# A change to a kernel

A Trainium2 kernel in Tile for eight cores. Each change is traced through the code before it is run; then its result is given, and at the end why.

## The inputs

From the reference program:

~~~python
D_MODEL = 2048
BATCH = 1
SEQ = 1024
DEPTH = 1
CHUNK = 64
MIX_WIDTH = D_MODEL
ATT_WIDTH = MIX_WIDTH // 2
HG_WIDTH = MIX_WIDTH - ATT_WIDTH
ATT_HEAD_DIM = 128
ATT_HEADS = ATT_WIDTH // ATT_HEAD_DIM
ATT_LEFT_CHUNKS = 8
ATT_BAND = ATT_LEFT_CHUNKS + 1
MAX_REL = 128
HG_EXPAND = 128
HG_HEADS = HG_WIDTH // HG_EXPAND
HG_KDIM = HG_EXPAND
HG_FDIM = HG_HEADS * HG_KDIM
HG_VDIM = HG_WIDTH // HG_HEADS
IN_SPLITS = (ATT_WIDTH, ATT_WIDTH, ATT_WIDTH, ATT_WIDTH, HG_FDIM, HG_FDIM, HG_WIDTH, HG_WIDTH)
IN_COLS = sum(IN_SPLITS)
EPS = 1e-6
kernel_name = "hymba_chunkattn_hgrn2_adaln_block"
_drawn_inputs = setup_float32
def setup_float32(seed: int = 0) -> dict:
    key = jax.random.key(0)
    ks = jax.random.split(key, 16)
    D = D_MODEL
    f32 = jnp.float32
    nrm = lambda k, s: jax.random.normal(k, s, f32)
    return {
        "x": nrm(ks[0], (BATCH, SEQ, D)),
        "c": nrm(ks[1], (BATCH, D)),
        "norm_g": 1.0 + 0.1 * nrm(ks[2], (DEPTH, D)),
        "w_ada": nrm(ks[3], (DEPTH, D, 3 * D)) * D ** -0.5,
        "b_ada": 0.01 * nrm(ks[4], (DEPTH, 3 * D)),
        "w_in": nrm(ks[5], (DEPTH, D, IN_COLS)) * D ** -0.5,
        "q_norm_g": 1.0 + 0.1 * nrm(ks[6], (DEPTH, ATT_HEAD_DIM)),
        "k_norm_g": 1.0 + 0.1 * nrm(ks[7], (DEPTH, ATT_HEAD_DIM)),
        "rel_bias": 0.5 * nrm(ks[8], (DEPTH, ATT_HEADS, 2 * MAX_REL + 1)),
        "lower_bounds": nrm(ks[9], (DEPTH + 1, HG_FDIM)),
        "hg_norm_g": 1.0 + 0.1 * nrm(ks[10], (DEPTH, HG_VDIM)),
        "w_out": nrm(ks[11], (DEPTH, MIX_WIDTH, D)) * MIX_WIDTH ** -0.5,
    }
def setup_float32(seed=0):
    import zlib
    import numpy as np
    out = dict(_drawn_inputs(seed))
    spreads = {}
    factors = {'b_ada': 5.985, 'q_norm_g': 8.0, 'k_norm_g': 8.0, 'rel_bias': 3.522, 'lower_bounds': 2.916}
    for name, (base, spread) in spreads.items():
        noise = np.random.default_rng([zlib.crc32(name.encode()), seed]).standard_normal(out[name].shape)
        drawn = base * np.exp(spread * noise) if base else spread * noise
        out[name] = __import__('jax').numpy.asarray(drawn.astype(out[name].dtype))
    for name, factor in factors.items():
        out[name] = (out[name] * factor).astype(out[name].dtype)
    return out
def setup_inputs():
    return {k: jnp.asarray(v).astype(jnp.bfloat16) for k, v in setup_float32(0).items()}
~~~

## The kernel

This version passes the check below.

~~~python
import numpy as np
from concourse import bass, mybir
from concourse.libnrt import PhysicalAddress, get_dma_mask_from_physical, logical_to_physical_core_id
AF = mybir.ActivationFunctionType
ALU = mybir.AluOpType
BF = mybir.dt.bfloat16
F32 = mybir.dt.float32
U8 = mybir.dt.uint8
ALLC = ("core_a", "core_b", "hbm")
EPS = 1e-6
NEG = -1.0e30
PIECES = (1, 1, 2, 2, 2, 2, 2, 2, 2)
KS = 10
HT = 512
WARM0, WARM1, WARM = 7, 5, 2
OUT_GROUPS = ((0, 2), (2, 2), (4, 2), (6, 1), (7, 1))
def input_shard_spec():
    return {"rel_bias": (None, ALLC, None), "lower_bounds": (None, ALLC), "w_ada": (None, ALLC, None), "c": (None, ALLC)}
def _level_masks():
    m = np.zeros((128, 5, 2 * HT // 4), np.uint8)
    s = np.arange(128)[:, None]
    for l in range(5):
        h = 1 << l
        t = np.array([c for c in range(128) if (c // h) % 2 == 1])[None, :]
        ok = (s // (2 * h) == t // (2 * h)) & ((s // h) % 2 == 0)
        m[:, l] = np.tile(ok.astype(np.uint8), (1, 4))
    return m.reshape(128, 5 * 256)
def kernel(tc, ins, outs):
    import ml_dtypes
    nc = tc.nc
    out = outs[0]
    x = ins["x"][0]
    w_in = ins["w_in"][0]
    w_ada = ins["w_ada"][0]
    w_out = ins["w_out"][0]
    groups = [list(range(8))]
    SYNC = mybir.DependencyInfo(mybir.DependencyClass.Sync, mybir.DependencyReason.DATA)
    mask_dram = nc.inline_tensor(_level_masks(), name="lvl_masks")
    ident_dram = nc.inline_tensor(np.eye(128).astype(ml_dtypes.bfloat16), name="ident_c")
    fscr = nc.dram_tensor("bias_scr", [768], BF, kind="Internal")
    ET = mybir.EngineType
    def dep(inst, on, kind=SYNC):
        tc.add_manual_dep(inst.ins, on.ins.name, kind, reason="load behind this instruction")
    def store(cc, g, dst, src, t0, n):
        flat = dst[:].rearrange("p r n c -> p r (n c)")
        for arm in tc.SwitchCoreId([ET.Pool, ET.SP], n=256):
            rank, node = arm.logical % 8, arm.node_id_4
            base = arm.logical - rank
            phys = [logical_to_physical_core_id(base + r, node) for r in range(8)]
            to = PhysicalAddress.from_phys(phys[0], node_id=node)
            masks = [get_dma_mask_from_physical(p, phys[0]) for p in phys]
            if rank:
                inc = masks[rank].bit_count()
                cc.remote_dma(flat[:, rank], src[:].rearrange("p n c -> p (n c)"), remote_sem=cc.sems[g], local_sem=cc.sems[-1], pid=to.pnc, routing_id=to.rid, dma_engine_mask=masks[rank])
                if g == len(OUT_GROUPS) - 1:
                    cc.wait_inc(cc.sems[-1], len(OUT_GROUPS) * inc, acquire_for_writing=[src[:]], block_collective=True)
            else:
                cc.wait_entry_barrier(synchronizes=[flat])
                cc.wait_inc(cc.sems[g], sum(m.bit_count() for m in masks[1:]), acquire=[flat])
                view = out[0].rearrange("(t p) (r c) -> p r t c", p=128, r=8)[:, :, t0:t0 + n, :]
                nc.sync.dma_start(out=view[:, 0], in_=src[:])
                for u in range(n):
                    nc.sync.dma_start(out=view[:, 1:8, u], in_=dst[:, 1:8, u])
    with (
        tc.sbuf_pool(name="const", bufs=1) as cp,
        tc.sbuf_pool(name="big", bufs=1) as bp,
        tc.psum_pool(name="pj", bufs=3, reuse_waits="tile") as pjp,
        tc.psum_pool(name="pw", bufs=3, reuse_waits="tile") as pwp,
        tc.psum_pool(name="psc", bufs=1, reuse_waits="tile") as psc,
    ):
        def pj(shape, dt=F32):
            return pjp.tile(shape, dt, name="pj", tag="pj")
        def pw(shape, dt=F32):
            return pwp.tile(shape, dt, name="pw", tag="pw")
        hpool = tc.sbuf_pool(name="hpool", bufs=1, side="right")
        hp = hpool.__enter__()
        spool = tc.sbuf_pool(name="start", bufs=1)
        sp = spool.__enter__()
        pid = nc.sync.partition_id()
        pidv = nc.vector.partition_id()
        modg = [bp.tile([128, 8, 16], F32, name=f"modg{j}") for j in range(3)]
        hg = [hp.tile([128, 8, n, 128], BF, name=f"hg{i}") for i, n in enumerate(PIECES)]
        mixh = [bp.tile([128, 8, HT], BF, name=f"mixh{s}") for s in range(2)]
        mixa = [bp.tile([128, 8, HT], BF, name=f"mixa{s}") for s in range(2)]
        NP = len(PIECES)
        x_sb = sp.tile([128, 2048], BF, name="x_sb")
        xn = sp.tile([128, 16, 128], BF, name="xn")
        prm = cp.tile([66, 128], BF, name="prm")
        prm2 = cp.tile([5, 128], BF, name="prm2")
        ident = cp.tile([128, 128], BF, name="ident")
        rb = cp.tile([1, 257], BF, name="rb")
        wm = [sp.tile([128, 2, 2048], BF, name=f"wm{j}") for j in range(2)]
        ws = sp.tile([128, 3, KS, 128], BF, name="ws")
        w_sb = bp.tile([128, 6, 16, 128], BF, name="w_sb")
        w_vi = bp.tile([128, 16, 2, 128], BF, name="w_vi")
        masks = cp.tile([128, 5, 256], U8, name="masks")
        wg = bp.tile([128, 2, 2048], BF, name="wg")
        wo = bp.tile([128, 16, 256], BF, name="wo")
        xr = bp.tile([128, 8, 256], BF, name="xr")
        wav = w_ada.rearrange("(k p) (j c) -> p k j c", p=128, j=3)
        wiv = w_in.rearrange("(k p) (j r s) -> p k j r s", p=128, j=8, r=8)
        TS = {5: 0, 4: 1, 1: 2, 0: 3, 3: 4, 7: 5}
        PA = (5, 4, 1)
        KT = [(hg[i], u) for i, n in enumerate(PIECES) for u in range(n)]
        def load_w(j, k0, k1):
            ks = slice(k0, k1)
            dst = w_vi[:, ks, 0 if j == 2 else 1, :] if j in (2, 6) else w_sb[:, TS[j], ks, :]
            return nc.sync.dma_start(out=dst, in_=wiv[:, ks, j, bass.ds(pid, 1), :].rearrange("p k r s -> p k (r s)"))
        def rhs(k, s):
            t, u = KT[k]
            return t[:, 4 * s:4 * s + 4, u, :]
        def lhs(k, r):
            t, u = KT[k]
            return t[:, r, u, :]
        with tc.collective(
            replica_groups=groups,
            shared_outs=[t[:] for t in (*modg[:2], *hg)],
            sems=2 + NP,
        ) as cc:
            sems = list(cc.sems)
            def gather(dst, src, pat, on=None):
                sem = sems.pop()
                inc = cc.remote_dma_broadcast_einops(dst, src, remote_sem=sem, repeat=pat)
                trig = cc.last_trigger
                if on is not None:
                    dep(trig, on)
                cc.wait_inc(sem, inc, acquire=[dst])
                return trig
            start = tc.manual_schedule(engines={ET.PE, ET.DVE, ET.Activation, ET.SP, ET.Pool})
            start.__enter__()
            nc.scalar.preload_act_table_set("exp_and_others")
            nc.scalar.dma_start(out=prm[0:2, :], in_=ins["c"].rearrange("o (a p) -> (o a) p", p=128))
            nc.scalar.dma_start(out=ident[:], in_=ident_dram[:, :])
            nc.scalar.dma_start(out=prm[2:50, :], in_=ins["b_ada"].rearrange("o (a p) -> (o a) p", p=128))
            nc.scalar.dma_start(out=prm[50:66, :], in_=ins["norm_g"].rearrange("o (a p) -> (o a) p", p=128))
            for i in range(2):
                nc.sync.dma_start(out=x_sb[:, i * 1024:(i + 1) * 1024], in_=x[bass.ds(pid * 128, 128), i * 1024:(i + 1) * 1024])
            nc.sync.dma_start(out=wm[1][:, :, 0:1024], in_=wav[:, :, 1, 0:1024])
            nc.sync.dma_start(out=wm[1][:, :, 1024:1536], in_=wav[:, :, 1, 1024:1536])
            nc.sync.dma_start(out=wm[1][:, :, 1536:2048], in_=wav[:, :, 1, 1536:2048])
            for j in PA:
                load_w(j, 0, 2)
            nc.sync.dma_start(out=rb[:], in_=ins["rel_bias"].rearrange("o h n -> (o h) n"))
            warm = sp.tile([128, HT], BF, name="warm")
            nc.vector.memset(warm[:], 0.0)
            ones = cp.tile([128, 128], BF, name="ones")
            nc.vector.memset(ones[:], 1.0)
            epst = cp.tile([128, 1], F32, name="epst")
            nc.vector.memset(epst[:], EPS)
            onef = cp.tile([128, 1], F32, name="onef")
            nc.vector.memset(onef[:], 1.0)
            mhalf = cp.tile([128, 1], F32, name="mhalf")
            nc.vector.memset(mhalf[:], -0.5)
            xt = [pw([128, 4, 128]) for _ in range(3)]
            xt.append(pj([128, 4, 128]))
            sct = psc.tile([128, 1024], F32, name="sc")
            misc = sct[:, 0:512]
            pprm = misc[:, 256:320].bitcast(BF)
            for i in range(WARM0):
                nc.tensor.matmul(sct[:, 512:1024], lhsT=warm[:, 0:128], rhs=warm[:], start=True, stop=True)
            nc.tensor.transpose(pprm[:, 0:66], prm[0:66, :], ident[0:66, 0:66])
            for i in range(WARM1):
                nc.tensor.matmul(sct[:, 512:1024], lhsT=warm[:, 0:128], rhs=warm[:], start=True, stop=True)
            prT = cp.tile([128, 66], F32, name="prT")
            nc.vector.tensor_copy(prT[:], pprm[:, 0:66])
            def mod_gemv(w, pm, fs, first=True, last=True):
                for f in fs:
                    for k in range(2):
                        nc.tensor.matmul(pm[:, f:f + 1], lhsT=w[:, k, f * 128:(f + 1) * 128], rhs=cact[:, k:k + 1], start=(first and f == fs[0] and k == 0), stop=(last and f == fs[-1] and k == 1))
            def mod_send(pm, j):
                m = cp.tile([128, 16], F32, name=f"msend{j}")
                return m, nc.vector.scalar_tensor_tensor(m[:], pm, 0.5, b8[:, 16 * j:16 * j + 16], op0=ALU.mult, op1=ALU.add)
            def mod_sum(j):
                m = cp.tile([128, 16], F32, name=f"mod{j}")
                nc.vector.tensor_reduce(out=m[:], in_=modg[j][:].rearrange("p r f -> p f r"), axis=mybir.AxisListType.X, op=ALU.add)
                return m
            xsq = sp.tile([128, 2048], BF, name="xsq")
            ssx = cp.tile([128, 3], F32, name="ssx")
            nc.scalar.activation(xsq[:, 0:1024], x_sb[:, 0:1024], AF.Square, scale=float(2048 ** -0.5), accum_out=ssx[:, 0:1])
            nc.vector.tensor_tensor_reduce(out=xsq[:, 1024:1536], in0=x_sb[:, 1024:1536], in1=x_sb[:, 1024:1536], scale=1.0 / 2048, scalar=EPS, op0=ALU.mult, op1=ALU.add, accum_out=ssx[:, 1:2])
            nc.scalar.activation(xsq[:, 1536:2048], x_sb[:, 1536:2048], AF.Square, scale=float(2048 ** -0.5), accum_out=ssx[:, 2:3])
            thc = cp.tile([128, 2], F32, name="thc")
            nc.scalar.activation(thc[:], prT[:, 0:2], AF.Tanh, scale=0.5)
            cact = cp.tile([128, 2], BF, name="cact")
            b8 = cp.tile([128, 48], F32, name="b8")
            nc.vector.tensor_scalar(b8[:], prT[:, 2:50], 0.125, None, op0=ALU.mult)
            nc.vector.tensor_scalar(b8[:, 16:32], b8[:, 16:32], 0.125, None, op0=ALU.add)
            rsx = cp.tile([128, 1], F32, name="rsx")
            nc.vector.scalar_tensor_tensor(rsx[:], ssx[:, 0:1], ssx[:, 1:2], ssx[:, 2:3], op0=ALU.add, op1=ALU.add)
            nc.vector.scalar_tensor_tensor(cact[:], thc[:], 1.0, prT[:, 0:2], op0=ALU.add, op1=ALU.mult)
            nc.gpsimd.tensor_tensor(rsx[:], rsx[:], mhalf[:], op=ALU.pow)
            dhi = cp.tile([128, 128], BF, name="dhi")
            dlo = cp.tile([128, 128], BF, name="dlo")
            nc.vector.tensor_scalar(dhi[:], ident[:], rsx[:], None, op0=ALU.mult)
            nc.vector.scalar_tensor_tensor(dlo[:], ident[:], rsx[:], dhi[:], op0=ALU.mult, op1=ALU.subtract)
            def turn(a0, a1):
                for a in range(a0, a1):
                    for i, d in enumerate((dhi, dlo)):
                        nc.tensor.matmul(xt[a % 4][:, a // 4, :], lhsT=x_sb[:, a * 128:(a + 1) * 128], rhs=d[:], start=(i == 0), stop=(i == 1))
            def evac(a, n=1):
                src = xt[a % 4][:, a // 4:a // 4 + n, :]
                dst = xn[:, a:a + 4 * n - 3:4, :]
                if a % 2 == 0:
                    nc.vector.tensor_copy(dst, src)
                else:
                    nc.scalar.copy(dst, src)
            pm1 = misc[:, 0:16]
            mod_gemv(wm[1], pm1, range(4, 16), last=False)
            mod_gemv(wm[1], pm1, range(0, 4), first=False)
            msend, msend_i = mod_send(pm1, 1)
            turn(0, 4)
            for a in range(4):
                evac(a)
            piece0 = [sum(PIECES[:i]) for i in range(NP + 1)]
            def send_x(i, on=None):
                return gather(hg[i][:], xn[:, piece0[i]:piece0[i + 1], :], "R p a t -> S p R a t", on)
            gather(modg[1][:], msend[:], "R p f -> S p R f")
            send_x(0)
            send_x(1)
            send_x(2)
            frow = cp.tile([1, 768], BF, name="frow")
            brev = sp.tile([128, 640], BF, name="brev")
            bias = cp.tile([128, 640], BF, name="bias")
            turn(4, 16)
            for a in (5, 7):
                evac(a, 3)
            nc.scalar.activation(frow[:, 0:256], rb[:, 1:257], AF.Copy, scale=-1.0)
            nc.scalar.activation(frow[:, 256:768], rb[:, 256:257].to_broadcast([1, 512]), AF.Copy, scale=-1.0)
            for i, (k0, k1) in enumerate(((2, 4), (4, 6))):
                for j in PA:
                    ld = load_w(j, k0, k1)
                    if i == 0 and j == PA[0]:
                        dep(ld, msend_i)
            for i in range(WARM):
                nc.tensor.matmul(misc[:], lhsT=warm[:, 0:128], rhs=warm[:], start=True, stop=True)
            sc_ = mod_sum(1)
            nc.vector.tensor_tensor(sc_[:], sc_[:], prT[:, 50:66], op=ALU.mult)
            def scale_w(k0, k1):
                for k in range(k0, k1):
                    nc.vector.tensor_scalar(ws[:, :, k, :], w_sb[:, 0:3, k, :], sc_[:, k:k + 1], None, op0=ALU.mult)
            scale_w(0, 2)
            for a in (4, 6):
                evac(a, 3)
            scale_w(2, 6)
            pf = [pj([128, HT]) for _ in range(2)]
            pq = [pj([128, HT]), pw([128, HT])]
            pk = [pw([128, HT]) for _ in range(2)]
            PAD = ((5, pf), (4, pq), (1, pk))
            bcol = cp.tile([128, 3], F32, name="bcol")
            bhalf = cp.tile([128, 2], F32, name="bhalf")
            def modulate(k):
                t, u = KT[k]
                v = t[:, :, u, :]
                if k not in (11, 13, 15):
                    nc.vector.tensor_scalar(v, v, sc_[:, k:k + 1], sh_[:, k:k + 1], op0=ALU.mult, op1=ALU.add)
                else:
                    nc.scalar.activation(v, v, AF.Identity, bias=sh_[:, k:k + 1], scale=sc_[:, k:k + 1])
            def mm_k(i, k):
                j, dst = PAD[i]
                w = ws[:, i, k, :] if k < KS else w_sb[:, i, k, :]
                return [nc.tensor.matmul(dst[s][:], lhsT=w, rhs=rhs(k, s), start=(k == 0), stop=(k == 15)) for s in range(2)]
            def after(insts, on):
                dep(insts[0], on)
            LATE = 14
            for k in range(LATE):
                M = mm_k(0, k)[0]
                for i in (1, 2):
                    mm_k(i, k)
                if k == 0:
                    send_x(3, M)
                    after([load_w(j, 6, 8) for j in PA], M)
                    nc.sync.dma_start(out=fscr[:].unsqueeze(0), in_=frow[:])
                    scale_w(6, 8)
                if k == 1:
                    send_x(4, M)
                    dep(nc.sync.dma_start(out=wm[0][:, :, 0:1024], in_=wav[:, :, 0, 0:1024]), M)
                    nc.sync.dma_start(out=wm[0][:, :, 1024:2048], in_=wav[:, :, 0, 1024:2048])
                if k == 2:
                    after([load_w(j, 8, 10) for j in PA], M)
                    scale_w(8, KS)
                if k == 3:
                    send_x(5, M)
                    after([load_w(j, 10, 12) for j in PA], M)
                if k == 5:
                    send_x(6, M)
                if k == 6:
                    pm0 = misc[:, 16:32]
                    mod_gemv(wm[0], pm0, range(16))
                    msend0, msend0_i = mod_send(pm0, 0)
                    after([load_w(j, 12, 14) for j in PA], msend0_i)
                    gather(modg[0][:], msend0[:], "R p f -> S p R f")
                if k == 7:
                    send_x(7, M)
                    after([load_w(j, 14, 16) for j in PA], M)
                    dep(nc.sync.dma_start(out=prm2[3:5, :], in_=ins["lower_bounds"][:, :]), M)
                    nc.sync.dma_start(out=prm2[0:1, :], in_=ins["q_norm_g"][:, :])
                    nc.sync.dma_start(out=prm2[1:2, :], in_=ins["k_norm_g"][:, :])
                    nc.sync.dma_start(out=prm2[2:3, :], in_=ins["hg_norm_g"][:, :])
                    nc.sync.dma_start(out=brev[:], in_=bass.AP(fscr, 0, [[1, 128], [1, 640]]))
                if k == KS - 1:
                    last_x = send_x(8, M)
                    for k0 in (0, 8):
                        for j in (2, 6):
                            ld = load_w(j, k0, k0 + 8)
                            if k0 == 0 and j == 2:
                                dep(ld, M)
                    nc.gpsimd.tensor_copy(bias[:], brev[:, ::-1])
                    nc.gpsimd.memset(bias[64:128, 0:64], -NEG)
                    nc.gpsimd.memset(bias[0:64, 576:640], -NEG)
                    sh_ = mod_sum(0)
                    shb = cp.tile([128, 16], BF, name="shb")
                    nc.vector.tensor_copy(shb[:], sh_[:])
                    for a in range(KS, 12):
                        modulate(a)
                    for a in range(KS):
                        modulate(a)
                if k == KS:
                    for i in range(3):
                        for a in range(KS):
                            nc.tensor.matmul(misc[:, 32 + i:33 + i], lhsT=w_sb[:, i, a, :], rhs=shb[:, a:a + 1], start=(i == 0 and a == 0), stop=(i == 2 and a == KS - 1))
                    nc.vector.tensor_copy(bcol[:], misc[:, 32:35])
                    nc.vector.tensor_scalar(bhalf[:], bcol[:, 0:2], 0.5, None, op0=ALU.mult)
                if k in (11, 13):
                    for a in (k + 1, k + 2):
                        modulate(a)
                if k == 11:
                    pp2 = misc[:, 384:392].bitcast(BF)
                    nc.tensor.transpose(pp2[:, 0:5], prm2[0:5, :], ident[0:5, 0:5])
            dep(nc.sync.dma_start(out=masks[:], in_=mask_dram[:, :].rearrange("p (l f) -> p l f", l=5)), M)
            for j in (0, 7, 3):
                for k0 in (0, 8):
                    load_w(j, k0, k0 + 8)
                if j == 0:
                    nc.sync.dma_start(out=wg[:], in_=wav[:, :, 2, :])
            nc.sync.dma_start(out=wo[:], in_=w_out.rearrange("(k p) (r c) -> p k r c", p=128, r=8)[:, :, bass.ds(pid, 1), :].rearrange("p k r c -> p k (r c)"))
            nc.sync.dma_start(out=xr[:], in_=x.rearrange("(tb p) (r c) -> p tb r c", p=128, r=8)[:, :, bass.ds(pid, 1), :].rearrange("p tb r c -> p tb (r c)"))
            for i in range(3):
                for k in range(LATE, 16):
                    mm_k(i, k)
            prT2 = cp.tile([128, 5], F32, name="prT2")
            nc.vector.tensor_copy(prT2[:], pp2[:, 0:5])
            qgf = cp.tile([128, 1], F32, name="qgf")
            nc.vector.tensor_scalar(qgf[:], prT2[:, 0:1], -float(128 ** -0.5), None, op0=ALU.mult)
            kgf = prT2[:, 1:2]
            ogf = cp.tile([128, 1], F32, name="ogf")
            nc.vector.tensor_scalar(ogf[:], prT2[:, 2:3], 0.5, None, op0=ALU.mult)
            lbt = cp.tile([128, 4], F32, name="lbt")
            nc.vector.tensor_tensor(lbt[:, 0:1], prT2[:, 3:4], prT2[:, 4:5], op=ALU.subtract)
            nc.scalar.activation(lbt[:, 0:1], lbt[:, 0:1], AF.Tanh, scale=0.5)
            nc.vector.tensor_scalar(lbt[:, 1:2], lbt[:, 0:1], -0.25, 0.25, op0=ALU.mult, op1=ALU.add)
            nc.vector.tensor_scalar(lbt[:, 2:3], lbt[:, 0:1], 0.25, 0.75, op0=ALU.mult, op1=ALU.add)
            nc.vector.tensor_scalar(lbt[:, 3:4], lbt[:, 1:2], 0.5, None, op0=ALU.mult)
            lbn = cp.tile([128, 1], F32, name="lbn")
            nc.vector.tensor_scalar(lbn[:], lbt[:, 1:2], -0.5, None, op0=ALU.mult)
            start.__exit__(None, None, None)
        with tc.collective(
            replica_groups=groups,
            shared_outs=[t[:] for t in (modg[2], *mixh, *mixa)],
            sems=5,
        ) as cc:
            sems = list(cc.sems)
            order = tc.manual_schedule(engines={ET.PE})
            order.__enter__()
            spool.__exit__(None, None, None)
            wpool = tc.sbuf_pool(name="work", bufs=2, reuse_waits="tile")
            wp = wpool.__enter__()
            def g4(t, h):
                return t[:].rearrange("p (m w h) -> p m w h", w=2, h=h)
            H = []
            for s in range(2):
                t2 = wp.tile([128, HT], F32, name="t2", tag="t2")
                nc.scalar.activation(t2[:], pf[s][:], AF.Tanh, bias=bhalf[:, 0:1], scale=0.5)
                P = wp.tile([128, HT], F32, name="P")
                nc.vector.tensor_scalar(P[:], t2[:], lbt[:, 1:2], lbt[:, 2:3], op0=ALU.mult, op1=ALU.add)
                kk = wp.tile([128, HT], F32, name="kk")
                nc.vector.tensor_scalar(kk[:], t2[:], lbn[:], lbt[:, 3:4], op0=ALU.mult, op1=ALU.add)
                kb = wp.tile([128, HT], BF, name="kb")
                nc.scalar.copy(kb[:], kk[:])
                Sf = wp.tile([128, HT], F32, name="Sf", tag="Sf")
                nc.gpsimd.memset(Sf[:], 1.0)
                H.append(dict(P=P, kk=kk, kb=kb, Sf=Sf))
            for s in range(2):
                t1 = wp.tile([128, HT], F32, name="t1", tag="t1")
                gate_last = nc.scalar.activation(t1[:], pq[s][:], AF.Tanh, bias=bhalf[:, 1:2], scale=0.5)
                q = wp.tile([128, HT], F32, name="q")
                nc.vector.tensor_scalar(q[:], pq[s][:], bcol[:, 1:2], None, op0=ALU.add)
                nc.vector.scalar_tensor_tensor(q[:], t1[:], 1.0, q[:], op0=ALU.add, op1=ALU.mult)
                qb = wp.tile([128, HT], BF, name="qb")
                nc.scalar.copy(qb[:], q[:])
                H[s].update(q=q, qb=qb, At=wp.tile([128, 4, 128], BF, name="At"))
            kraw = [wp.tile([128, HT], F32, name="kraw", tag="att") for s in range(2)]
            for s in range(2):
                nc.scalar.activation(kraw[s][:], pk[s][:], AF.Identity, bias=bcol[:, 2:3])
            pool_last = []
            def diag(s):
                d = H[s]
                G = pw([128, 4, 128])
                for c in range(4):
                    nc.tensor.matmul(G[:, c, :], lhsT=d["kb"][:, c * 128:(c + 1) * 128], rhs=d["qb"][:, c * 128:(c + 1) * 128], start=True, stop=True)
                nc.vector.tensor_tensor(d["At"][:], G[:], ident[:].unsqueeze(1).to_broadcast([128, 4, 128]), op=ALU.mult)
            def level(s, l):
                d = H[s]
                q, P, kk, At, Sf = d["q"], d["P"], d["kk"], d["At"], d["Sf"]
                h = 1 << l
                m = HT // (2 * h)
                X = wp.tile([128, HT], BF, name="X", bufs=3)
                nc.gpsimd.tensor_tensor(g4(X, h)[:, :, 0, :], g4(kk, h)[:, :, 0, :], g4(Sf, h)[:, :, 0, :], op=ALU.mult)
                nc.vector.tensor_tensor(g4(X, h)[:, :, 1, :], g4(q, h)[:, :, 1, :], g4(P, h)[:, :, 1, :], op=ALU.mult)
                nc.gpsimd.tensor_tensor(g4(Sf, h)[:, :, 0, :], g4(Sf, h)[:, :, 0, :], g4(P, h)[:, :, 1, h - 1:h].to_broadcast([128, m, h]), op=ALU.mult)
                nc.vector.tensor_tensor(g4(P, h)[:, :, 1, :], g4(P, h)[:, :, 1, :], g4(P, h)[:, :, 0, h - 1:h].to_broadcast([128, m, h]), op=ALU.mult)
                G = pw([128, 4, 64])
                for c in range(4):
                    cs = slice(c * 64 // h, (c + 1) * 64 // h)
                    nc.tensor.matmul(G[:, c, :], lhsT=X[:, c * 128:(c + 1) * 128], rhs=g4(X, h)[:, cs, 1, :], start=True, stop=True)
                if l < 5:
                    nc.vector.copy_predicated(
                        At[:].rearrange("p c t -> p (c t)").rearrange("p (m w h) -> p m w h", w=2, h=h)[:, :, 1, :],
                        masks[:, l, :].rearrange("p (m h) -> p m h", h=h),
                        G[:].rearrange("p c t -> p (c t)").rearrange("p (m h) -> p m h", h=h))
                else:
                    for j in range(64 // h):
                        b0 = 2 * h * j
                        nc.scalar.copy(At[b0:b0 + h, :, b0 + h:b0 + 2 * h], G[b0:b0 + h, :, j * h:(j + 1) * h])
            def finish(s):
                d = H[s]
                d["qP"] = qP = wp.tile([128, HT], BF, name="qP")
                nc.vector.tensor_tensor(qP[:], d["q"][:], d["P"][:], op=ALU.mult)
                kS = wp.tile([128, HT], BF, name="kS")
                pool_last.append(nc.gpsimd.tensor_tensor(kS[:], d["kk"][:], d["Sf"][:], op=ALU.mult))
                pks = pw([128, 4, 128], BF)
                for c in range(4):
                    nc.tensor.transpose(pks[:, c, :], kS[:, c * 128:(c + 1) * 128], ident[:])
                d["kST"] = kST = wp.tile([128, 4, 128], BF, name="kST")
                nc.scalar.copy(kST[:], pks[:])
            vi = bp.tile([128, 8, 2, 128], BF, name="vi")
            def state(s):
                d = H[s]
                pd = pw([128, 4, 128])
                for c in range(4):
                    nc.tensor.matmul(pd[:, c, :], lhsT=d["kST"][:, c, :], rhs=vi[:, 4 * s + c, 1, :], start=True, stop=True)
                S = wp.tile([128, 4, 128], F32, name="S", tag="Sf")
                d["S"], d["Sb"] = S, wp.tile([128, 4, 128], BF, name="Sb")
                prev = H[0]["S"][:, 3, :] if s else None
                for c in range(4):
                    if prev is None:
                        nc.vector.tensor_copy(S[:, c, :], pd[:, c, :])
                    else:
                        nc.vector.scalar_tensor_tensor(S[:, c, :], prev, d["P"][:, c * 128 + 127:c * 128 + 128], pd[:, c, :], op0=ALU.mult, op1=ALU.add)
                    prev = S[:, c, :]
                nc.gpsimd.tensor_copy(d["Sb"][:], S[:])
            def sumsq(src):
                sq = wp.tile([128, HT], BF, name="sq")
                nc.scalar.activation(sq[:], src, AF.Square)
                return sq
            norm_last = []
            def rstd(sq):
                p = pw([128, HT])
                nc.tensor.matmul(p[:], lhsT=ones[:], rhs=sq[:], start=True, stop=True)
                r = wp.tile([128, HT], F32, name="r")
                nc.scalar.activation(r[:], p[:], AF.Ln, bias=epst[:], scale=1.0 / 128)
                norm_last.append(nc.scalar.activation(r[:], r[:], AF.Exp, scale=-0.5))
                return r
            def hg_out(s):
                d = H[s]
                po = pw([128, 4, 128])
                for c in range(4):
                    inter = d["Sb"][:, c - 1, :] if c else (H[0]["Sb"][:, 3, :] if s else None)
                    nc.tensor.matmul(po[:, c, :], lhsT=vi[:, 4 * s + c, 1, :], rhs=d["At"][:, c, :], start=True, stop=inter is None)
                    if inter is not None:
                        nc.tensor.matmul(po[:, c, :], lhsT=inter, rhs=d["qP"][:, c * 128:(c + 1) * 128], start=False, stop=True)
                d["po"] = po[:].rearrange("p c t -> p (c t)")
                d["sq"] = sumsq(d["po"])
            def hg_norm(s):
                d = H[s]
                r = rstd(d["sq"])
                d["on"] = on = wp.tile([128, HT], F32, name="on")
                nc.vector.scalar_tensor_tensor(on[:], d["po"], ogf[:], r[:], op0=ALU.mult, op1=ALU.mult)
            kT = bp.tile([128, 2, HT], BF, name="kT")
            qT = bp.tile([128, 2, HT], BF, name="qT")
            kTf = kT[:].rearrange("p s t -> p (s t)")
            att = []
            A = [dict() for _ in range(8)]
            def scores(i_):
                d, (s, c) = A[i_], divmod(i_, 4)
                j0 = max(0, i_ - 4)
                nk = i_ + 1 - j0
                W = nk * 128
                d["j0"], d["nk"] = j0, nk
                sc = psc.tile([128, 1024], F32, name="sc")
                lq = qT[:, s, c * 128:(c + 1) * 128]
                nc.tensor.matmul(sc[:, 0:min(W, 512)], lhsT=lq, rhs=kTf[:, j0 * 128:j0 * 128 + min(W, 512)], start=True, stop=True)
                if W > 512:
                    nc.tensor.matmul(sc[:, 512:W], lhsT=lq, rhs=kTf[:, j0 * 128 + 512:j0 * 128 + W], start=True, stop=True)
                sb = wp.tile([128, 640], F32, name="sb")
                mx = wp.tile([128, 1], F32, name="mx")
                nc.vector.tensor_tensor_reduce(out=sb[:, 0:W], in0=sc[:, 0:W], in1=bias[:, 640 - W:640], scale=1.0, scalar=3.0e38, op0=ALU.add, op1=ALU.min, accum_out=mx[:])
                d["Pm"] = Pm = wp.tile([128, 640], BF, name="Pm", tag="Pm", bufs=3)
                sm = wp.tile([128, 1], F32, name="sm")
                nc.scalar.activation(Pm[:, 0:W], sb[:, 0:W], AF.Exp, scale=-1.0, bias=mx[:], accum_out=sm[:])
                nc.vector.reciprocal(sm[:], sm[:])
                nc.vector.tensor_scalar(Pm[:, 0:W], Pm[:, 0:W], sm[:], None, op0=ALU.mult)
            def probsT(i_):
                d = A[i_]
                nk = d["nk"]
                pt = pw([128, 5, 128], BF)
                for j in range(nk):
                    nc.tensor.transpose(pt[:, j, :], d["Pm"][:, j * 128:(j + 1) * 128], ident[:])
                d["PT"] = PT = wp.tile([128, 5, 128], BF, name="PT")
                if i_ % 2:
                    nc.vector.tensor_copy(PT[:, 0:nk, :], pt[:, 0:nk, :])
                else:
                    nc.scalar.copy(PT[:, 0:nk, :], pt[:, 0:nk, :])
            def values(i_):
                d, (s, c) = A[i_], divmod(i_, 4)
                if c == 0:
                    att.append(wp.tile([128, 4, 128], F32, name="att", tag="att"))
                pa = pw([128, 128])
                for j in range(d["nk"]):
                    nc.tensor.matmul(pa[:], lhsT=vi[:, d["j0"] + j, 0, :], rhs=d["PT"][:, j, :], start=(j == 0), stop=(j == d["nk"] - 1))
                nc.scalar.copy(att[s][:, c, :], pa[:])
            plan = []
            def pump():
                for f in (plan.pop(0) if plan else ()):
                    f()
            def proj(j, s):
                p = pj([128, HT])
                for k in range(16):
                    nc.tensor.matmul(p[:], lhsT=w_sb[:, TS[j], k, :], rhs=rhs(k, s), start=(k == 0), stop=(k == 15))
                    if k % 4 == 3:
                        pump()
                return p
            def preload_ln():
                with tc.issue_after(gate_last.ins):
                    nc.scalar.preload_act_table_set("natural_log_exp_and_others")
            qk = {}
            def qk_sq(j, s, p):
                qk[j, s] = (p, sumsq(p[:]))
            def qk_norm(j, s):
                p, sq = qk[j, s]
                r = rstd(sq)
                dst, g = (kT, kgf) if j == 1 else (qT, qgf[:])
                nc.vector.scalar_tensor_tensor(dst[:, s, :], p[:], g, r[:], op0=ALU.mult, op1=ALU.mult)
            gd = wp.tile([128, 2, 2, 128], BF, name="gd", bufs=1)
            def send_gate():
                pg = pw([128, 16])
                mod_gemv(wg, pg, range(16))
                msend2, _ = mod_send(pg[:], 2)
                gather(modg[2][:], msend2[:], "R p f -> S p R f")
            def make_gate():
                gsum = mod_sum(2)
                gcol = cp.tile([128, 2], F32, name="gcol")
                nc.vector.tensor_copy(gcol[:], gsum[:, bass.ds(pidv * 2, 2)])
                for i in range(2):
                    nc.vector.tensor_scalar(gd[:, 0, i, :], ident[:], gcol[:, i:i + 1], None, op0=ALU.mult)
                    nc.vector.scalar_tensor_tensor(gd[:, 1, i, :], ident[:], gcol[:, i:i + 1], gd[:, 0, i, :], op0=ALU.mult, op1=ALU.subtract)
            def use_gate():
                pg = pw([128, 256])
                for i in range(2):
                    nc.tensor.matmul(pg[:], lhsT=ones[:], rhs=gd[:, i, :, :].rearrange("p i c -> p (i c)"), start=(i == 0), stop=(i == 1))
                gate = cp.tile([128, 256], F32, name="gate")
                nc.scalar.copy(gate[:], pg[:])
                for k in range(0, 16, 4):
                    nc.gpsimd.tensor_tensor(wo[:, k:k + 4, :], wo[:, k:k + 4, :], gate[:].unsqueeze(1).to_broadcast([128, 4, 256]), op=ALU.mult)
            from functools import partial as F
            lv = [[F(level, s, l) for s in range(2)] for l in range(7)]
            plan = [[preload_ln, F(qk_sq, 1, 0, kraw[0]), F(qk_sq, 1, 1, kraw[1])], [F(diag, 0), F(diag, 1)], lv[0], [F(qk_norm, 1, 0)] + lv[1], [F(qk_norm, 1, 1)] + lv[2], lv[3], lv[4], []]
            for tp in range(4):
                p = pj([128, 2, 256])
                for u in range(2):
                    for k in range(16):
                        nc.tensor.matmul(p[:, u, :], lhsT=lhs(k, 2 * tp + u), rhs=w_vi[:, k, :, :].rearrange("p j c -> p (j c)"), start=(k == 0), stop=(k == 15))
                    if u == 1:
                        nc.scalar.copy(vi[:, 2 * tp:2 * tp + 2, :, :].rearrange("p u j c -> p u (j c)"), p[:])
                    pump()
            Zp = {}
            def zact(j, s):
                p = Zp[j, s]
                t1 = wp.tile([128, HT], F32, name="t1", tag="t1")
                with tc.issue_after(norm_last[-1].ins):
                    nc.scalar.activation(t1[:], p[:], AF.Tanh, scale=0.5)
                z = wp.tile([128, HT], F32, name="t2", tag="t2")
                nc.vector.scalar_tensor_tensor(z[:], t1[:], 1.0, p[:], op0=ALU.add, op1=ALU.mult)
                Z[j, s] = z
            def mix_h(s):
                m = wp.tile([128, HT], BF, name="mh", tag="m")
                nc.vector.tensor_tensor(m[:], H[s]["on"][:], Z[7, s][:], op=ALU.mult)
                gather(mixh[s][:], m[:], "R p t -> S p R t")
            def mix_a(s):
                m = wp.tile([128, HT], BF, name="ma", tag="m")
                nc.vector.scalar_tensor_tensor(m[:], att[s][:].rearrange("p c t -> p (c t)"), 0.5, Z[3, s][:], op0=ALU.mult, op1=ALU.mult)
                gather(mixa[s][:], m[:], "R p t -> S p R t")
            Z = {}
            plan = [
                [send_gate, F(lv[5][0])], [F(lv[5][1])], [F(lv[6][0])], [F(lv[6][1])],
                [F(finish, 0)], [F(finish, 1), F(qk_norm, 0, 0)], [F(state, 0), make_gate], [F(state, 1), F(scores, 0)],
                [F(hg_out, 0)], [F(hg_out, 1), F(qk_norm, 0, 1), F(scores, 1)], [F(hg_norm, 0), use_gate, F(probsT, 0)], [F(hg_norm, 1), F(values, 0), F(scores, 2)],
                [F(probsT, 1)], [F(values, 1), F(scores, 3)], [F(zact, 7, 0), F(mix_h, 0), F(probsT, 2)], [F(values, 2), F(scores, 4)],
                [F(zact, 3, 0), F(probsT, 3)], [F(values, 3), F(scores, 5)], [F(mix_a, 0), F(probsT, 4)], [F(values, 4), F(scores, 6)],
                [F(zact, 7, 1), F(mix_h, 1), F(probsT, 5)], [F(values, 5), F(scores, 7)], [F(probsT, 6)], [F(values, 6)],
            ]
            for s in range(2):
                qk_sq(0, s, proj(0, s))
            for s in range(2):
                for j in (7, 3):
                    Zp[j, s] = proj(j, s)
            zact(3, 1)
            osend = [bp.tile([128, n, 256], BF, name=f"osend{g}") for g, (t0, n) in enumerate(OUT_GROUPS)]
            pos = [None] * len(OUT_GROUPS)
            def part(g, src, kb_):
                tile0, n = OUT_GROUPS[g]
                if kb_:
                    pos[g] = pj([128, n, 256])
                for u in range(n):
                    s, t0 = (tile0 + u) // 4, (tile0 + u) % 4 * 128
                    for r in range(8):
                        nc.tensor.matmul(pos[g][:, u, :], lhsT=src[s][:, r, t0:t0 + 128], rhs=wo[:, kb_ + r, :], start=(kb_ == 8 and u == 0 and r == 0), stop=(kb_ == 0 and u == n - 1 and r == 7))
            part(0, mixh, 8)
            probsT(7)
            part(0, mixa, 0)
            values(7)
            mix_a(1)
        hpool.__exit__(None, None, None)
        opool = tc.sbuf_pool(name="opool", bufs=1, side="right")
        op = opool.__enter__()
        og = [op.tile([128, 8, n, 256], BF, name=f"og{g}") for g, (t0, n) in enumerate(OUT_GROUPS)]
        with tc.collective(replica_groups=groups, shared_outs=[t[:] for t in og], sems=len(OUT_GROUPS) + 1, stream='out') as cc:
            def emit(g):
                t0, n = OUT_GROUPS[g]
                nc.vector.tensor_tensor(osend[g][:], pos[g][:], xr[:, t0:t0 + n, :], op=ALU.add)
                store(cc, g, og[g], osend[g], t0, n)
            for kind, g in (("e", 0), ("h", 1), ("a", 1), ("h", 2), ("a", 2), ("h", 3), ("a", 3), ("h", 4), ("a", 4)):
                if kind == "h":
                    part(g, mixh, 8)
                elif kind == "a":
                    part(g, mixa, 0)
                if kind != "h":
                    emit(g)
            order.__exit__(None, None, None)
        opool.__exit__(None, None, None)
        wpool.__exit__(None, None, None)
~~~

## The check

Each version is built for the chip and then run in the instruction-level simulator with its race detector on. The run must end, and the outputs must be finite and agree with the reference within bounds. A version can fail by a data race, a semaphore race, a deadlock, NaN or inf, wrong values, a read of memory that it has not written, or a refusal by the build. The simulator fills memory that was never written with NaN and refuses most reads of bytes that still belong to an earlier tile. Tile gives a tile its slot at its first write; tiles of one tag take their slots in the order in which the code first writes them, while other ready work may be reordered; a deadlock over slots is found when the kernel is built.

## Change 1, to the kernel above

~~~diff
--- before.py
+++ after.py
@@ -12,7 +12,7 @@
 PIECES = (1, 1, 2, 2, 2, 2, 2, 2, 2)
 KS = 10
 HT = 512
-WARM0, WARM1, WARM = 7, 5, 2
+WARM0, WARM1, WARM = 7, 7, 1
 OUT_GROUPS = ((0, 2), (2, 2), (4, 2), (6, 1), (7, 1))
 def input_shard_spec():
     return {"rel_bias": (None, ALLC, None), "lower_bounds": (None, ALLC), "w_ada": (None, ALLC, None), "c": (None, ALLC)}
@@ -159,10 +159,10 @@
             for i in range(WARM0):
                 nc.tensor.matmul(sct[:, 512:1024], lhsT=warm[:, 0:128], rhs=warm[:], start=True, stop=True)
             nc.tensor.transpose(pprm[:, 0:66], prm[0:66, :], ident[0:66, 0:66])
+            prT = cp.tile([128, 66], F32, name="prT")
+            nc.vector.tensor_copy(prT[:], pprm[:, 0:66])
             for i in range(WARM1):
                 nc.tensor.matmul(sct[:, 512:1024], lhsT=warm[:, 0:128], rhs=warm[:], start=True, stop=True)
-            prT = cp.tile([128, 66], F32, name="prT")
-            nc.vector.tensor_copy(prT[:], pprm[:, 0:66])
             def mod_gemv(w, pm, fs, first=True, last=True):
                 for f in fs:
                     for k in range(2):
@@ -205,11 +205,13 @@
                 else:
                     nc.scalar.copy(dst, src)
             pm1 = misc[:, 0:16]
-            mod_gemv(wm[1], pm1, range(4, 16), last=False)
-            mod_gemv(wm[1], pm1, range(0, 4), first=False)
+            mod_gemv(wm[1], pm1, range(0, 12), last=False)
+            turn(0, 1)
+            evac(0)
+            turn(1, 4)
+            mod_gemv(wm[1], pm1, range(12, 16), first=False)
             msend, msend_i = mod_send(pm1, 1)
-            turn(0, 4)
-            for a in range(4):
+            for a in range(1, 4):
                 evac(a)
             piece0 = [sum(PIECES[:i]) for i in range(NP + 1)]
             def send_x(i, on=None):
@@ -559,11 +561,11 @@
                     nc.tensor.matmul(pg[:], lhsT=ones[:], rhs=gd[:, i, :, :].rearrange("p i c -> p (i c)"), start=(i == 0), stop=(i == 1))
                 gate = cp.tile([128, 256], F32, name="gate")
                 nc.scalar.copy(gate[:], pg[:])
-                for k in range(0, 16, 4):
+                for k in (8, 12, 0, 4):
                     nc.gpsimd.tensor_tensor(wo[:, k:k + 4, :], wo[:, k:k + 4, :], gate[:].unsqueeze(1).to_broadcast([128, 4, 256]), op=ALU.mult)
             from functools import partial as F
             lv = [[F(level, s, l) for s in range(2)] for l in range(7)]
-            plan = [[preload_ln, F(qk_sq, 1, 0, kraw[0]), F(qk_sq, 1, 1, kraw[1])], [F(diag, 0), F(diag, 1)], lv[0], [F(qk_norm, 1, 0)] + lv[1], [F(qk_norm, 1, 1)] + lv[2], lv[3], lv[4], []]
+            plan = [[preload_ln, F(qk_sq, 1, 0, kraw[0]), F(qk_sq, 1, 1, kraw[1])], [F(diag, 0)], [F(diag, 1)] + lv[0], [F(qk_norm, 1, 0)] + lv[1], [F(qk_norm, 1, 1)] + lv[2], lv[3], lv[4], []]
             for tp in range(4):
                 p = pj([128, 2, 256])
                 for u in range(2):
@@ -588,15 +590,17 @@
             def mix_a(s):
                 m = wp.tile([128, HT], BF, name="ma", tag="m")
                 nc.vector.scalar_tensor_tensor(m[:], att[s][:].rearrange("p c t -> p (c t)"), 0.5, Z[3, s][:], op0=ALU.mult, op1=ALU.mult)
-                gather(mixa[s][:], m[:], "R p t -> S p R t")
+                trig = gather(mixa[s][:], m[:], "R p t -> S p R t")
+                if s == 1:
+                    pass
             Z = {}
             plan = [
                 [send_gate, F(lv[5][0])], [F(lv[5][1])], [F(lv[6][0])], [F(lv[6][1])],
                 [F(finish, 0)], [F(finish, 1), F(qk_norm, 0, 0)], [F(state, 0), make_gate], [F(state, 1), F(scores, 0)],
-                [F(hg_out, 0)], [F(hg_out, 1), F(qk_norm, 0, 1), F(scores, 1)], [F(hg_norm, 0), use_gate, F(probsT, 0)], [F(hg_norm, 1), F(values, 0), F(scores, 2)],
-                [F(probsT, 1)], [F(values, 1), F(scores, 3)], [F(zact, 7, 0), F(mix_h, 0), F(probsT, 2)], [F(values, 2), F(scores, 4)],
-                [F(zact, 3, 0), F(probsT, 3)], [F(values, 3), F(scores, 5)], [F(mix_a, 0), F(probsT, 4)], [F(values, 4), F(scores, 6)],
-                [F(zact, 7, 1), F(mix_h, 1), F(probsT, 5)], [F(values, 5), F(scores, 7)], [F(probsT, 6)], [F(values, 6)],
+                [F(hg_out, 0)], [F(qk_norm, 0, 1), F(scores, 1)], [F(hg_norm, 0), F(probsT, 0)], [F(hg_out, 1), F(values, 0)],
+                [F(probsT, 1), F(scores, 2)], [F(hg_norm, 1), F(values, 1)], [use_gate, F(scores, 3)], [F(zact, 7, 0), F(mix_h, 0), F(probsT, 2)],
+                [F(values, 2), F(scores, 4)], [F(zact, 3, 0), F(probsT, 3)], [F(values, 3), F(scores, 5)], [F(mix_a, 0), F(probsT, 4)],
+                [F(zact, 7, 1), F(mix_h, 1), F(values, 4), F(scores, 6)], [F(probsT, 5)], [F(values, 5), F(scores, 7)], [F(probsT, 6)],
             ]
             for s in range(2):
                 qk_sq(0, s, proj(0, s))
@@ -606,7 +610,7 @@
             zact(3, 1)
             osend = [bp.tile([128, n, 256], BF, name=f"osend{g}") for g, (t0, n) in enumerate(OUT_GROUPS)]
             pos = [None] * len(OUT_GROUPS)
-            def part(g, src, kb_):
+            def part(g, src, kb_, between=None):
                 tile0, n = OUT_GROUPS[g]
                 if kb_:
                     pos[g] = pj([128, n, 256])
@@ -614,11 +618,16 @@
                     s, t0 = (tile0 + u) // 4, (tile0 + u) % 4 * 128
                     for r in range(8):
                         nc.tensor.matmul(pos[g][:, u, :], lhsT=src[s][:, r, t0:t0 + 128], rhs=wo[:, kb_ + r, :], start=(kb_ == 8 and u == 0 and r == 0), stop=(kb_ == 0 and u == n - 1 and r == 7))
+                if between is not None and u == 0:
+                    between()
+            def last_mix():
+                values(7)
+                mix_a(1)
             part(0, mixh, 8)
+            values(6)
             probsT(7)
             part(0, mixa, 0)
-            values(7)
-            mix_a(1)
+            last_mix()
         hpool.__exit__(None, None, None)
         opool = tc.sbuf_pool(name="opool", bufs=1, side="right")
         op = opool.__enter__()
~~~

### Trace

1. The hunks, in order.
   - a) `WARM0, WARM1, WARM = 7, 7, 1`: counts of filler matmuls into `sct[:, 512:1024]` and `misc`.
   - b) The `prT` copy moves above the `WARM1` loop; it reads `pprm`, in the first bank of `sct`.
   - c) The `pm1` GEMV is split into f 0..11 and f 12..15, with `turn(0, 1)`, `evac(0)` and `turn(1, 4)` between. It touches `misc`, `xt[0..3]`, `xn`, `wm[1]`.
   - d) `use_gate` scales `wo` blocks in the order 8, 12, 0, 4.
   - e) First plan: `diag(1)` moves into the slot of `lv[0]`.
   - f) `mix_a` names its trigger and has a dead `if`.
   - g) Second plan reordered: tags `pw`, `pj`, `sq`, `PT`, `Pm`, `att`, `t2`, `m`, and `psc`.
   - h) `part` gains `between`; `values(6)` goes after `part(0, mixh, 8)`; `last_mix()` wraps `values(7)` and `mix_a(1)`.

2. Hunks a and b. Could a filler matmul spoil `pprm` before `prT` is copied? `WARM0` and `WARM1` write columns 512..1023 of an fp32 tile, which is the second 2 KiB. `pprm` is `misc[:, 256:320]`, in the first. The Trainium skill's PSUM page says that a starting matmul clears flags only in its own bank and that different banks do not collide, so the copy may overlap the fillers. The single remaining `WARM` matmul writes all of `misc` after `mod_send` has read `pm1` in code order; that pair is a tracked read-then-write on one tile. No reader needs the second repetition.

3. Hunk c, accumulation. First call: fs = 0..11, `first=True`, so `start` is true only at f=0, k=0, and `last=False` means no stop. For f=1, k=0 the bit is clear, so the value overwrites; k=1 adds. f=11 behaves alike. Second call: fs = 12..15, `first=False`, so nothing clears; columns 12..15 still have clear bits from f=0, so k=0 overwrites and k=1 adds, with stop at f=15, k=1. All 16 columns are covered once.
   Does `turn` between them clear those bits? It starts groups in `xt[0..3]`, three `pw` tiles and one `pj` tile, each [128, 4, 128] fp32, a full bank of its own. The `misc` bank is untouched.

4. Hunk c, operands. f 0..11 reads `wm[1]` columns 0..1535, the first two loads; f 12..15 reads 1536..2047, the third. `cact`, `dhi` and `dlo` are all written above these lines. `evac(0)` reads `xt[0][:, 0, :]`, written by `turn(0, 1)`.
   Is there a cycle in the manual order? VectorE: `cact`, `dhi`, `dlo`, `evac(0)`, `mod_send`. TensorE: GEMV 0..11, `turn(0,1)`, `turn(1,4)`, GEMV 12..15. `evac(0)` waits for `turn(0,1)`, which needs only earlier VectorE results. `mod_send` waits for GEMV 15, which waits on no VectorE work after `dlo`. No cycle.
   `turn(4, 16)` later writes `xt[0]` beside the evacuated columns, with `evac(0)` already recorded as reader; a=1..3 are evacuated by `range(1, 4)`, so `xn[:, 0:4]` is complete before `send_x(0)`, `send_x(1)` and `send_x(2)`. Pool still sends `modg[1]` first, and the order of `sems.pop()` is unchanged.

5. Hunk d. The four blocks are disjoint slices of `wo`, each written once. `part(0, mixh, 8)` reads 8..15 and comes after `use_gate` at slot 14, so the reads follow the scaling as data dependencies.

6. Hunk e. The plan still has eight entries against 4 × 2 pumps. `diag(1)` precedes `lv[0]`, whose `level(1, 0)` overlays `At` of half 1, so the base value is written first. `pw` starts full with `pq[1]` and two `pk`; those are read by `q` and `kraw` before any diag. Each G is freed by one VectorE operation.

7. Hunk g, counts. Six projections of four pumps give 24; the new list has six rows of four, 24. Pumps 0-3 are in `proj(0,0)`, 4-7 in `proj(0,1)`, 8-11 in (7,0), 12-15 in (3,0), 16-19 in (7,1), 20-23 in (3,1).
   Key uses: `qk_norm(0,1)` at 9, after pump 7. `zact(7,0)` at 15, after 11. `zact(3,0)` at 17, after 15. `zact(7,1)` at 20, after 19. No dictionary key is used early.
   Scores sit at 7, 9, 12, 14, 16, 18, 20, 22; `probsT(0..6)` at 10, 12, 15, 17, 19, 21, 23; `values(0..5)` at 11, 13, 16, 18, 20, 22. Every i is in the order scores, probsT, values. `scores(4)` at 16 needs `qT` half 1, from 9. `mix_a(0)` at 19 follows `values(3)` at 18.

8. Hunk g, the `pw` slots (three). From pump 8: po0, r01, rh0, pt0, po1, pa0, pt1, rh1, pa1, pg, pt2. po1 lives until `on` in `hg_norm(1)`, which needs rh1.
   Does rh1 wait for po1? Under strict rotation, po1 takes the second slot and rh1 comes three tiles later into it: a cycle. That rotation is not how slots are given: the passing order po0, po1, r01, rh0 would put rh0 on po0 by the same rule and could never build. Slots come from the free ones. At rh1, pa0 frees with its copy to `att` and pt1 with its copy to `PT`; neither waits for later TensorE work. The old order held po0 and po1 together, while the new one holds one po at a time.
   At pt0, po0, r01 and rh0 occupy all three; r01 frees after its `Ln`, whose matmul is earlier. Closed.

9. Other tags.
   - `PT`, two: PT2 (15) needs `values(0)` (11); PT4 (19) needs `values(2)` (16); PT6 (23) needs `values(4)` (20); PT7 needs `values(5)` (22).
   - `Pm`, three: Pm3 (14) needs `probsT(0)` (10); Pm5 (18) needs 15; Pm7 (22) needs 19.
   - `sq`: half 0 at 8 takes the slot freed at 5, half 1 at 11 the one freed at 9.
   - `t2`: Z[7,1] at 20 follows `mix_h(0)` at 15; Z[3,1] follows `mix_a(0)` at 19.
   - `att`: half 1 at 20 needs `kraw` read by `qk_norm(1, 1)`, done in the first plan.
   - `pj`: `proj(3,1)` can use the slot freed by `zact(7,0)` at 15; `pos[0]` the one freed by `zact(3,0)` at 17.
   - `m` and the gathers: mixh0, mixa0, mixh1, mixa1, the same order and semaphores as before.

10. Does TensorE stall across cores? `use_gate` at 14 waits for `modg[2]`, sent at pump 0. `part(0, mixh, 8)` covers tiles 0 and 1, so only `mixh[0]`, sent at 15; `part(0, mixa, 0)` needs `mixa[0]`, sent at 19. No send depends on TensorE work after the wait on it.

11. Hunks f and h. `if s == 1: pass` does nothing. `between` is None at every call, and the test stands after the `u` loop, short-circuited. `values(6)` has `PT` from 23, and it precedes `probsT(7)`. `pos[0]` accumulates in its own `pj` bank, so the `pw` tiles of `values(6)` and `probsT(7)` cannot clear its bits. `last_mix()` runs `values(7)` after `probsT(7)`, then `mix_a(1)` with att[1] complete and Z[3,1] set by `zact(3, 1)`.

12. Weighing. No fault was found. The riskiest new access is rh1 while po1 is held; it closes because `hg_out(1)` now comes after `hg_norm(0)` and the two tiles beside po1 are drained by copies to `att` and `PT`. The next is the split `pm1` group, closed by `first=False` on the second call. The forecast is a pass.

Verdict before the run: it passes the check (chance of passing: 90 in 100).

### Result

The version passed the check.

## Why change 1 passed

A near version read memory that it had not written, or went out of bounds:

~~~text
concourse.bass_interp.WorkerFailure: Worker process crashed during simulation: 2 (exit code 1), 3 (exit code 1), 4 (exit code 1), 5 (exit code 1), 6 (exit code 1), 8 (exit code 1)
Worker 2 raised RuntimeError: Attempt to read data for sbuf tensor mixa1_134 (id: 21) accessed memory that's uninitialized
(The other workers' errors are in this exception's `raised`, and on stderr.)
~~~

From that version to this one:

~~~diff
--- before.py
+++ after.py
@@ -624,7 +624,9 @@
                 values(7)
                 mix_a(1)
-            part(0, mixh, 8, F(values, 6))
+            part(0, mixh, 8)
+            values(6)
             probsT(7)
-            part(0, mixa, 0, last_mix)
+            part(0, mixa, 0)
+            last_mix()
         hpool.__exit__(None, None, None)
         opool = tc.sbuf_pool(name="opool", bufs=1, side="right")
~~~

The place most easily broken is the tail, where `values(6)` left the plan and `values(7)` and `mix_a(1)`, plain calls before, moved into `last_mix`. The calls are now direct: `values(6)`, `probsT(7)`, then `last_mix()`, which runs `values(7)` and `mix_a(1)`. `mix_a(1)` holds the only `gather` into `mixa[1]`.

The near version handed `F(values, 6)` and `last_mix` to `part` as `between`. The test `if between is not None and u == 0:` is indented to the level of `for u in range(n):`, so it runs once, after the loop. Group 0 has n = 2, so u is then 1, and neither callback ran. No core sent `mixa[1]`. The final loop still reads it: `("a", 2)` covers tiles 4 and 5, so s = 1. That fits the message, `sbuf tensor mixa1_134` "accessed memory that's uninitialized". That `part(2, mixa, 0)` is the first such read is likely; the message names only the tensor. In the passing version `between` stays None and the test does nothing.

The deciding rule comes from the code (a Python loop variable keeps its last value) and from the check's refusal of unwritten memory.

The rest also holds: the split `pm1` group starts once, and the `turn` matmuls between its two calls write other banks.

On a chip. No chip run of this version is shown, and a pass in the simulator leaves that open.

The trace in hindsight. Step 11 decided it: it saw that `between` is None at every call, that its test stands after the `u` loop, and that `last_mix()` runs `mix_a(1)` directly. It did not add that a callback passed there would be lost for n = 2.

Recounted against the code: 24 pumps and 24 plan entries, 8 in the first plan; scores at 7, 9, 12, 14, 16, 18, 20, 22; the `pw` sequence from pump 8; the `PT` and `Pm` reuse points. All agree.

Step 8's doubt about rh1 rested partly on inferring slot assignment from the passing order; the build's acceptance settles it. The race detector's silence covers the early `prT` copy in the simulator.

To carry over. When a change hands work to a callback guarded by a loop variable, check whether the guard stands inside the loop and what the variable holds there. If it never fires, look for the buffers that only the callback fills and find who reads them.
